# A change to a kernel

A Trainium2 kernel in raw Bass. Each change is traced through the code before it is run; then its result is given, and at the end why.

## The inputs

From the reference program:

~~~python
D_MODEL = 1024
BATCH = 1
SEQ = 1024
DEPTH = 1
DEC_BATCH = 8
DEC_SEQ = 4
PAST_LEN = 2048
PAGE_SIZE = 128
NORM_EPS = 1e-6
SSD_D_INNER = D_MODEL
SSD_HEAD_DIM = 64
SSD_N_HEADS = SSD_D_INNER // SSD_HEAD_DIM
SSD_N_GROUPS = 4
SSD_D_STATE = 128
SSD_CONV = 4
SSD_CHUNK = 128
SSD_CONV_DIM = SSD_D_INNER + 2 * SSD_N_GROUPS * SSD_D_STATE
ATT_WINDOWS = (128, 512, 2048)
ATT_DILATIONS = (1, 4, 16)
ATT_N_GROUPS = 3
ATT_HEADS = 8
ATT_HEAD_DIM = 64
ATT_WIDTH = ATT_HEADS * ATT_HEAD_DIM
ROPE_DIM = ATT_HEAD_DIM // 4
ROPE_THETA = 500000.0
MEM_LEN = 256
MEM_HEADS = 4
MEM_HEAD_DIM = 128
MEM_WIDTH = MEM_HEADS * MEM_HEAD_DIM
N_BRANCHES = 3
IN_SIZES = (SSD_D_INNER, SSD_CONV_DIM, SSD_N_HEADS, ATT_N_GROUPS * 3 * ATT_WIDTH, ATT_WIDTH, MEM_WIDTH, MEM_WIDTH, N_BRANCHES * D_MODEL)
D_IN_PROJ = sum(IN_SIZES)
NEG_INF = -1e30
kernel_name = 'hybrid_ssd_dilated_attn_decoder_step'
~~~

The reference program's inputs, by name, type and shape:

~~~text
x_prompt: float32 [1, 1024, 1024]
x_sample: float32 [8, 4, 1024]
mem_prompt: float32 [1, 256, 1024]
cache_win128_kv: float32 [8, 128, 2, 8, 64]
cache_win512_kv: float32 [8, 512, 2, 8, 64]
cache_win2048_kv: float32 [8, 2048, 2, 8, 64]
cache_mem_kv: float32 [8, 256, 2, 4, 128]
state_conv: float32 [8, 3, 2048]
state_ssm: float32 [8, 16, 64, 128]
norm_in_w: float32 [1024]
w_in: float32 [1024, 12304]
conv_w: float32 [4, 2048]
conv_b: float32 [2048]
dt_bias: float32 [16]
a_log: float32 [16]
d_skip: float32 [16]
ssd_norm_w: float32 [1024]
mem_norm_w: float32 [1024]
w_mem_kv: float32 [1024, 1024]
w_br_ssd: float32 [1024, 1024]
w_br_att: float32 [512, 1024]
w_br_mem: float32 [512, 1024]
w_out: float32 [1024, 1024]
norm_f_w: float32 [1024]
~~~

## The kernel

This version passes the check below. Parts that the changes do not touch are left out, as marked.

~~~python
from contextlib import ExitStack
import numpy as np
import concourse.bass as bass
from concourse import mybir
F32 = mybir.dt.float32
F32R = mybir.dt.float32r
ALU = mybir.AluOpType
ACT = mybir.ActivationFunctionType
AX = mybir.AxisListType.X
P = 128
D = 1024
KT8 = D // P
SEQ = 1024
NB = SEQ // P
BS, TS = 8, 4
NS = BS * TS
TOK = SEQ + NS
MEM = 256
HEADS, HD = 8, 64
AW = HEADS * HD
MH, MD = 4, 128
GROUPS = ((128, 1), (512, 4), (2048, 16))
NG = len(GROUPS)
SH, SP, SG, SN = 16, 64, 4, 128
CONV = 4
CD = D + 2 * SG * SN
C_Z, C_XBC, C_DT = 0, D, D + CD
C_QKV = C_DT + SH
C_ZATT = C_QKV + NG * 3 * AW
C_QMEM = C_ZATT + AW
C_ZMEM = C_QMEM + MH * MD
C_GATE = C_ZMEM + MH * MD
EPS = 1e-6
CW = 256
THIRD = TOK // 3
OROW = AW + 2 * HEADS
HROW = OROW // 2
HH = HEADS // 2
NFT = 48
FT_XBC, FT_GATE, FT_QMEM, FT_ZMEM = 0, 16, 40, 44
# ... lines 41 to 85 left out
CONST, CONST_AT = constants()
NCONST = CONST.shape[1]
NAMES = ['x_prompt', 'x_sample', 'mem_prompt', 'cache_win128_kv', 'cache_win512_kv', 'cache_win2048_kv',
         'cache_mem_kv', 'state_conv', 'state_ssm', 'norm_in_w', 'w_in', 'conv_w', 'conv_b', 'dt_bias', 'a_log',
         'd_skip', 'ssd_norm_w', 'mem_norm_w', 'w_mem_kv', 'w_br_ssd', 'w_br_att', 'w_br_mem', 'w_out', 'norm_f_w']
N_MEM_FILL, N_TAIL_FILL, N_SAMPLE_FILL = 8, 2, 9
PASSES = ((1, 4),)
PASS_AT = {1: 0}
def last_part(y):
    return 2 * y + 1 if y < BS // 2 else 4 * y - BS // 2 - 1
def plan():
    chunks, sched = [], []
    def chunk(kind, detail, src, col):
        chunks.append((kind, detail, src, col))
        return len(chunks) - 1
# ... lines 101 to 108 left out
    def project(n):
        kind = chunks[n][0]
        if kind in ("mk", "mv"):
# ... lines 112 to 120 left out
        return steps
    units = []
    def unit(*u):
        units.append(u)
        return len(units) - 1
    def beside(todo, fillers):
        steps = []
        for n in fillers:
            steps += [[s] for s in project(n) + [("split", n)]]
        return around(todo, steps)
    def heads_steps(qkv):
        steps, waiting = [], []
        for n in qkv:
            kind = chunks[n][0]
            for t in range(NB + 1):
                now = [waiting.pop(0)] if len(waiting) >= 3 or (kind == "v" and waiting) else []
                steps.append(now + [("tok", n, t)])
                if kind != "v" and t < NB:
                    waiting.append(("turn", n, t))
            steps.append([("split", n)])
        return steps
    def around(todo, steps):
        groups = []
        for i in range(len(todo) + 1):
            cur, old = todo[i:i + 1], todo[i - 1:i] if i else []
            groups.append([("scores", a) for a in cur] + [("ptrans", a) for a in old])
            groups.append([("softmax", a) for a in cur])
            groups.append([("pv", a) for a in old])
        return spread(groups, steps)
    def spread(groups, steps):
        out, done = [], 0
        for i, g in enumerate(groups):
            out += g
            upto = len(steps) * (i + 1) // len(groups)
            for step in steps[done:upto]:
                out += step
            done = upto
        return out
    k0, k1, v0, v1 = mem_chunks
    def row_step(i):
        return [("norm_v", i)] + [("norm_h", i - 1)] * (i >= 1) + [("norm_a", i + 1)] * (i < 10) + [("norm_l", i - 2)] * (i >= 2) + [("norm_x", i)]
    T, E, turn = (lambda n, t: ("tok", n, t)), (lambda n, t: ("mem_out", n, t)), (lambda n: ("turn", n, 0))
    L = lambda n: ("low", n)
    between = {2: [("load0", 0)], 3: [("split0", 0)], 4: [("low0", 0), ("load0", 1), T(k0, 0)], 5: [T(k0, 1), E(k0, 0), ("split0", 1)],
               6: [("low0", 1), E(k0, 1), T(k1, 0)], 7: [turn(k0), T(k1, 1), E(k1, 0)], 8: [E(k1, 1), ("turned", k0), ("split", k0)],
               9: [L(k0), ("dt_w",), T(v0, 0), turn(k1)],
               10: [("norm_h", 10), ("norm_l", 9), ("norm_l", 10), ("turned", k1), T(v0, 1), E(v0, 0), ("split", k1), L(k1), E(v0, 1)]}
    sched += [("norm_a", 0)]
    for i in range(11):
        sched += row_step(i) + between.get(i, [])
    sched += [T(v1, 0), T(v1, 1), E(v1, 0), ("split", v0), L(v0), ("dt",), E(v1, 1), ("split", v1), L(v1), ("dt_out",)]
    for n in qm + zm:
        sched += project(n) + [("split", n)]
        if n == qm[0]:
            sched.insert(len(sched) - 4, ("dt_rows",))
    fillers = []
    def take(k):
        got = []
        for _ in range(k):
            if fill_src:
                got.append(chunk(*fill_src.pop(0)))
        return got
    sched += beside([unit("mem", t) for t in range(NB)], take(N_MEM_FILL))
    todo = []
    for g in range(NG):
        for h in range(2):
            qkv = [chunk(k, (g, h), "w_in", C_QKV + g * 3 * AW + j * AW + CW * h) for j, k in enumerate("qkv")]
            if h == 0 and g in PASS_AT:
                sched.insert(len(sched) - 1, ("perm", PASS_AT[g]))
            sched += around(todo, heads_steps(qkv))
            todo = [unit("att", g, b, h) for b in range(NB)]
    sched += beside(todo, take(N_TAIL_FILL))
    sets = []
    for b in range(BS):
        for t in range(TS):
            sets += [("att", b, g, t) for g in (1, 2)]
    sets += [("att", b, 0, None) for b in range(BS)]
    sets += [("mem", b, k, None) for b in range(BS) for k in range(MEM // P)]
    values = []
    for b in range(BS):
        values += [("att", b, g, t) for t in range(TS) for g in (1, 2)] + [("att", b, 0, None)]
    values += [("mem", b, k, None) for b in range(BS) for k in range(MEM // P)]
    part_end = [9 * b + 8 for b in range(BS)] + [9 * BS + 2 * b + 1 for b in range(BS)]
    def gate_steps(k):
        steps = []
        for n in take(k):
            steps += [[s] for s in project(n) + [("split", n)]]
        return steps
    steps = gate_steps(N_SAMPLE_FILL)
# ... lines 210 to 214 left out
        side += [[("sprep", g)], []]
    group, weight = [], 0
    for n, x in enumerate(sets):
        group.append(("skey", n))
        weight += 1
        if weight >= 4:
            side.append(group)
            group, weight = [], 0
    side += [group + [("skey", len(sets))], [("ssoft", 0)], [], [], [("ssoft", 1)], [], [], [("ssoft", 2)], [], []]
    sval = []
    for n in range(len(values)):
        sval.append([("sval", n)])
        sval[-1] += [("sod", x) for x in range(2 * BS) if part_end[x] + 2 == n]
        sval[-1] += [("soT", y) for y in range(5) if part_end[last_part(y)] + 5 == n]
    side += [sum(sval[i:i + 8], []) for i in range(0, len(sval), 8)]
    sched += spread(side, steps)
    steps = gate_steps(1)
    for i, x in enumerate([[("sod", 15)], [("soT", 5)], [("sout", 2)], [], [("ssd_setup",)], [("tail",)], [("ssd_dA",)]]):
        sched += x + steps[i]
    core = []
    for c in range(NB):
        core.append([("ssd", c, 0)] + ([("ssd", c - 1, 5)] if c else []))
        core += [[("ssd", c, 1)], [("ssd", c, 2)]]
        core.append(([("ssd", c - 1, 6)] if c else []) + [("ssd", c, 3)])
        core.append([("ssd", c, 4)])
    core += [[("ssd", NB - 1, 5)], [("ssd", NB - 1, 6)], [("ssd_state",)], [("ssd", NB, 0)]]
    core += [[("ssd", NB, q)] for q in (1, 2, 3)]
    core += [[(q, b)] for b in range(BS) for q in ("ssd_sb", "ssd_sd", "ssd_so")]
    core += [[("ssd_st",)], [("ssd_sy",)]]
    core += [[("ssd", NB, q)] for q in (4, 5, 6)] + [[], []] + [[("yb", k)] for k in range(KT8)]
    n_gate, n_ya = 31, 4
    core[n_gate - 3] += [("yal", k) for k in range(3)]
    for i in range(n_ya):
        core[n_gate + i] += [("yal", k) for k in ((3, 4), (5, 6), (7,), ())[i]]
        core[n_gate + i] += [("ya", 2 * i), ("ya", 2 * i + 1)]
    sched += spread(core[:n_gate], gate_steps(len(fill_src)))
    for x in core[n_gate:n_gate + n_ya]:
        sched += x
    steps = []
    for i in range(4):
        n = chunk("p1", 2 * i, "att+mem", CW * i)
        for f in range(2):
            ft = 2 * i + f
            for br in range(2):
                for j in range(3):
                    steps.append([("p1", n, f, br, j)])
                    if j == 0 and (ft, br) != (0, 0) and ft + br < KT8:
                        steps[-1].append(("p1g", ft + br, 1 - br))
        steps.append([("split", n)])
    sched += spread(core[n_gate + n_ya:], steps)
    for i in range(4):
        n = chunk("p2", 2 * i, "w_br_ssd", CW * i)
        sched += [("p2", n, f, j) for f in range(2) for j in range(3)] + [("split", n)]
    for i in range(4):
        n = chunk("out", i, "w_out", CW * i)
        sched += [("out", n, t) for t in range(NB + 1)] + [("split", n)]
    for s in [s for s in sched if s[0] == "silu" and s[2] == 1]:
        i = sched.index(s)
        sched.insert(i + 3, sched.pop(i))
    for s in [s for s in sched if s[0] == "split" and ("low", s[1]) not in sched]:
        i = sched.index(s)
        later = [k for k in range(i + 1, min(i + 16, len(sched))) if sched[k][0] == "pv" or sched[k][0] == "ssd" and sched[k][2] == 3]
        at = (later[0] if later else i) + 1
        sched.insert(at + (sched[at][0] == "turn" if at < len(sched) else 0), ("low", s[1]))
    return chunks, sched, units, sets, values, part_end
def build_program(nc, io, outs):
    chunks, sched, units, sets, values, part_end = plan()
    n_chunks = len(chunks)
    order = {}
    kinds = {}
    for s in sched:
        order[s] = kinds.setdefault(s[0], 0)
        kinds[s[0]] += 1
    proj = {}
    for s in sched:
        if s[0] in ("tok", "feat", "p1", "p2", "out"):
            proj[s] = len(proj)
    n_act_proj = sum(s[0] in ("tok", "feat") for s in sched)
    slot_of, slot_stores, turned = {}, [], {}
    for s in sched:
        if s[0] != "tok":
            continue
        _, n, t = s
        kind, detail = chunks[n][0], chunks[n][1]
        if kind == "mv" or (kind == "v" and t < NB):
            continue
        slot_of[s] = len(slot_of)
        if kind == "mk" or kind in ("z", "za") or t == NB:
            stores = 1
        elif kind == "q":
            stores = 0
        else:
            g = detail[0]
            stores = ((t == NB - 1), (t % 2), 1)[g]
        slot_stores.append(int(stores))
    for s in sched:
        if s[0] == "turn":
            turned[s] = len(turned)
# ... lines 313 to 319 left out
    stored_before = [[0] * 4]
    for c, k in enumerate(slot_stores):
        row = list(stored_before[-1])
        row[c % 4] += k
# ... lines 324 to 333 left out
    o_use, o_count = {}, 0
    for a, u in enumerate(units):
        o_count += 1
        o_use[a] = o_count - 1
    n_mem = sum(u[0] == "mem" for u in units)
    first_att = {(g, h): n_mem + NB * (2 * g + h) for g in range(NG) for h in range(2)}
    assert all(units[first_att[g, h] + b] == ("att", g, b, h) for g, h in first_att for b in range(NB))
    def half_free(g, h):
        return n_mem if g == 0 else first_att[g - 1, h] + NB
# ... lines 343 to 351 left out
    def place_hi(u, k):
        return ((k - 1) % 6 if k < 6 else 13 - k) if u >= perm_at[0] else k
    def place_lo(u, k):
        return (k - 1) % KT8 if u >= perm_at[0] else k
    with ExitStack() as ctx:
        def sem(name):
            return ctx.enter_context(nc.semaphore(name))
        def sb(stack, name, shape, dt=F32):
            return stack.enter_context(nc.sbuf_tensor(name, shape, dt))
        def dram(name, shape):
            return nc.dram_tensor(name, shape, F32, kind="Internal").ap()
# ... lines 363 to 370 left out
        bank = [ctx.enter_context(nc.psum_tensor(f"bank{i}", [P, 512], F32)) for i in range(8)]
        con = sb(ctx, "con", [P, NCONST])
        def table(name):
            a, b = CONST_AT[name]
            return con[:, a:b]
# ... lines 376 to 439 left out
        QT = sb(area, "QT", [P, 4, SEQ])
        KTt = sb(area, "KT", [P, 4, SEQ])
        V = sb(area, "V", [P, NB, AW])
# ... lines 443 to 451 left out
        NRING = 6
# ... lines 453 to 561 left out
        def wsrc(n):
            _, _, src, col = chunks[n]
            if src == "att+mem":
                halves = [io["w_br_att"][:, col:col + CW], io["w_br_mem"][:, col:col + CW]]
            else:
                halves = [io[src][512 * i:512 * i + 512, col:col + CW] for i in range(2)]
            return [a.rearrange("(k p) n -> p k n", p=P) for a in halves]
        def token_cols(buf, k, g, b):
            if g == 2 and PASSES[PASS_AT.get(2, 0)][1] == 4:
                lo = 2 * P * (b % 4) + b // 4
                return buf[:, k, lo:lo + 2 * P - 1:2]
            return buf[:, k, P * b:P * b + P]
        def kv_rows(g, b, kv, c0, n):
            out = outs[2 + g].rearrange("a t s h d -> (a t) s (h d)")[:, kv, c0:c0 + n]
            if g == 0:
                return [(0, P, out)] if b == NB - 1 else []
            if g == 1:
                return [(0, P, out.rearrange("(i r) c -> r i c", r=4)[b // 2])] if b % 2 else []
            return [(0, P, out.rearrange("(i r) c -> r i c", r=8)[b])]
        def perm_pairs(buf, lo, hi, spare):
            steps = [(buf[:, a, :], buf[:, a + 1, :].bitcast(F32)) for a in range(lo, hi - 1)]
            return steps + [(buf[:, hi - 1, :], spare)]
        def perm_out(i, dst):
            old, new = PASSES[i]
            if old == 4 and new == 8:
                return dst[:, 0:SEQ].rearrange("p (e r n) -> p r e n", e=2, r=4)
            return dst[:, 0:SEQ].rearrange("p (r n) -> p r n", r=new if old == 1 else SEQ // old)
        def perm_in(i, src):
            old, new = PASSES[i]
            if old == 4 and new == 8:
                return src[:, 0:SEQ].rearrange("p (r n e) -> p r e n", e=2, r=4)
            return src[:, 0:SEQ].rearrange("p (n r) -> p r n", r=new if old == 1 else SEQ // old)
        def third_parts(u, j):
# ... lines 595 to 598 left out
            for r in range(4):
                a, b = max(lo, 256 * r), min(hi, 256 * r + 256)
                if a < b:
                    first = 4 * (a - 256 * r) + r
# ... lines 603 to 606 left out
        def feat_done_stores(k):
            return 16 * (k // 2)
        n_qz = 2 * MH
        def qz_stored(eng):
            for j in range(2):
                eng.wait_ge(s_fst[j], 16 * n_qz // 2)
        def kept(ft):
            return qmem[:, ft - FT_QMEM, :] if ft < FT_ZMEM else zmem[:, ft - FT_ZMEM, :]
        def norm_src(i):
            if i < 2:
                return io["mem_prompt"].rearrange("a (n p) d -> (a n) p d", p=P)[i], P
            if i < 10:
                return io["x_prompt"].rearrange("a (n p) d -> (a n) p d", p=P)[i - 2], P
            return io["x_sample"].rearrange("b t d -> (b t) d"), NS
        def norm_dst(i, hi, q):
            ks = slice(4 * q, 4 * q + 4)
            if i < 2:
                return (memTh if hi else memTl)[:, ks, P * i:P * i + P]
            n = P if i < 10 else NS
            return (hTh if hi else hTl)[:, ks, P * (i - 2):P * (i - 2) + n]
        def keys(a):
            u = units[a]
            if u[0] == "mem":
                return 2, None, 0
            _, g, b, _ = u
            if g == 2:
                return 1, "two", b
            if b == 0 or (g == 1 and b % 2 == 0):
                return 1, "diag", b
            return 2, "prev", b - 1
# ... lines 637 to 754 left out
        s_yal = sem("s_yal")
# ... lines 756 to 769 left out
        for n, (kind, b, g, t) in enumerate(sets):
# ... lines 771 to 777 left out
        def keys_evicted(eng, v):
            if on_act[v]:
                eng.wait_ge(s_skA, sum(on_act[:v + 1]))
            else:
                eng.wait_ge(s_skD, v + 1 - sum(on_act[:v + 1]))
        dt_cols = fraw_a[0:2 * SH, 3:3 + TOK]
        def fraw_of(c):
            return fraw_a if c % 2 == 0 else fraw_b
        def kv_loads(i):
            return 16 * len(range(i, 2 * len(sets), NRING))
        def v_hi(n):
            return v_high[:, n % 4, :]
        def v_lo(n):
            return v_low[:, n % 4, :] if n % 4 < 3 else v_last
        def part_bank(x):
            return bank[4 + x % 4]
        def turned_with(x):
            return x // 2 if x < BS else BS // 2 + (x - BS) // 4
        def prev_slot(b):
            return yst[:, :, :] if b % 2 else xflat[:, D:2 * D].rearrange("p (i n) -> p i n", i=8)
        def btb(b):
            return (Lflat if b % 2 == 0 else xflat)[0:NS, 512:1024]
        def sprev(b):
            return state if b % 2 == 0 else xdt
        def snew(b):
            return (Lflat[:, D:2 * D] if b % 2 == 0 else yo[:, :]).rearrange("p (i n) -> p i n", i=8)
        def ya_slot(k):
            return (yraw, acc1, acc0)[k % 3][:, :]
        def acc_of(ft):
            return (acc0, acc1)[ft % 2]
        raw_gates = [chunks[s[1]][1] + s[2] for s in sched[sched.index(("ssd_dA",)):] if s[0] == "feat" and s[3] == 2]
        gate_no, n_sig = {}, 0
        for ft in range(KT8):
# ... lines 811 to 813 left out
        for ft in range(KT8):
            n_sig += FT_GATE + ft in raw_gates
            gate_no["p2", ft] = n_sig
        def yb_slot(k):
            return (yraw2, gate2, acc2)[k % 3][:, :]
        def yst_of(c):
            return yst if c < NB else yst2
        def Lm_of(c, q):
            if c < NB:
                return Lm[:, 4 * q:4 * q + 4, :]
            return Lflat[0:NS, P * q:P * q + P].rearrange("p (h n) -> p h n", h=4)
        def D_of(c, q):
            m = P if c < NB else NS
            return bank[3 + q % 2][0:m, 0:4 * m].rearrange("p (h n) -> p h n", h=4)
# ... lines 828 to 831 left out
        def wait_row_stores(eng, s):
            for i in range(4):
                eng.wait_ge(s_row[i], 16 * stored_before[slots_before[s]][i])
            for i in range(2):
                eng.wait_ge(s_ost[i], 16 * o_stores_before[-1][i])
        def wait_part1_stores(eng):
            eng.wait_ge(s_vst, 16 * v_stores_total)
            for i in range(4):
                eng.wait_ge(s_row[i], 16 * stored_before[-1][i])
            for i in range(2):
                eng.wait_ge(s_fst[i], feat_done_stores(stored_feats["sout", 2] - 2 + 1 - i))
                eng.wait_ge(s_ost[i], 16 * o_stores_before[-1][i])
            for i in range(2):
                eng.wait_ge(s_tail[i], 16 * 16)
        def gates_stored(eng):
            for i in range(2):
                eng.wait_ge(s_fst[i], 16 * ((len(feat_no) - i + 1) // 2))
        def merge_free(eng):
            eng.wait_ge(s_pv, len(units))
        def late_free(eng):
            eng.wait_ge(s_sost, 32 * (NG + 1))
            eng.wait_ge(s_sv, len(sets))
        def last_free(eng):
            eng.wait_ge(s_tls, 16 * 9)
            for i in range(2):
                eng.wait_ge(s_est[i], 16 * BS // 2)
        block = ctx.enter_context(nc.Block())
        @block.sync
        def _(sp):
            def load_prev(b):
                src = io["state_ssm"][b].rearrange("h p n -> (h p) n").rearrange("(i q) n -> q i n", q=P)
                sp.dma_start(prev_slot(b), src).then_inc(s_eld[b % 2], 16)
            def load_gate(ft, br):
                sp.dma_start(gate1[:, br, :], featT[FT_GATE + 8 * (br + 1) + ft]).then_inc(s_g1[br], 16)
            for s in sched:
# ... lines 867 to 888 left out
                elif s[0] == "merge":
                    b = s[1]
                    if b == 0:
                        wait_row_stores(sp, s)
                        sp.wait_ge(s_pv, len(units))
                    if b >= 2:
                        sp.wait_ge(s_mgd, b - 1)
# ... lines 896 to 944 left out
                elif s[0] == "yal":
# ... lines 946 to 948 left out
                    if k >= 3:
                        sp.wait_ge(s_yal, k - 2)
                    sp.dma_start(ya_slot(k), yT[8 + k]).then_inc(s_kv[k % 3], 16)
                    if k == 3:
# ... lines 953 to 962 left out
                elif s[0] == "yb":
# ... lines 964 to 968 left out
                    if k >= 3:
                        sp.wait_ge(s_yal, KT8 + k - 2)
                    sp.dma_start(yb_slot(k), yT[k]).then_inc(s_kv[k % 3], 16)
                elif s[0] == "p2" and s[3] == 0:
                    ft = chunks[s[1]][1] + s[2]
                    if ft == 0:
                        sp.wait_ge(s_yal, KT8 + KT8)
                        for i in range(2):
                            sp.wait_ge(s_p1st[i], 16 * KT8 // 2)
# ... lines 978 to 1184 left out
        def _(act):
            nchain = [0]
            def link(ins):
                nchain[0] += 1
                ins.then_inc(s_act, 1)
                act.wait_ge(s_act, nchain[0])
            def split_hi(n):
                act.wait_ge(s_w, 32 * (n + 1))
                if n >= 2:
                    act.wait_ge(s_pj, chunk_end[n - 2])
                act.activation(w_hi[:, n % 2, :, :], w_raw[:, :, :], ACT.Copy).then_inc(s_whi, 1)
            def value_hi(n):
                q = len(sets) + n
                act.wait_ge(s_kv[q % NRING], 16 * (q // NRING + 1))
                if n >= 4:
                    act.wait_ge(s_sv, n - 3)
                act.activation(v_hi(n), kvring[:, q % NRING, :], ACT.Copy).then_inc(s_vh, 1)
            for s in sched:
# ... lines 1203 to 1415 left out
                elif s[0] == "ya":
                    k = s[1]
                    if k == 0:
                        act.wait_ge(s_pj, n_act_proj)
                    act.wait_ge(s_kv[k % 3], kv_loads(k % 3) + 16 * (k // 3 + 1))
                    act.activation(yAh[:, k, :], ya_slot(k), ACT.Copy).then_inc(s_yah, 1)
# ... lines 1422 to 1514 left out
        def _(dve):
            nchain = [0]
            def link(ins):
                nchain[0] += 1
                ins.then_inc(s_dve, 1)
                dve.wait_ge(s_dve, nchain[0])
            def split_lo(n):
                dve.wait_ge(s_whi, n + 1)
                dve.tensor_tensor(w_lo[:, n % 2, :, :], w_raw[:, :, :], w_hi[:, n % 2, :, :].bitcast(F32),
                                  ALU.subtract).then_inc(s_wlo, 1)
            def value_lo(n):
                q = len(sets) + n
                dve.wait_ge(s_vh, n + 2)
                dve.tensor_tensor(v_lo(n), kvring[:, q % NRING, :], v_hi(n).bitcast(F32), ALU.subtract).then_inc(s_vl, 1)
            zero_col = table("diag")[:, 0:1]
            where = [(g, tok) for _, g, tok in key_prod.values()]
            def sum_heads(x):
                g, tok = where[x]
                dve.wait_ge(s_km, x + 1)
                dve.tensor_reduce(sT[:, g, 8 * tok:8 * tok + 8], prod[:, x % 2, :].rearrange("p (h d) -> p h d", h=HEADS),
                                  AX, ALU.add).then_inc(s_kr, 1)
            link(dve.memset(fraw_a[:, 0:3], 0.0))
            link(dve.memset(dtv[:, P:], 0.0))
            for s in sched:
# ... lines 1539 to 1577 left out
                elif s[0] == "tok" and chunks[s[1]][0] in ("q", "k"):
# ... lines 1579 to 1593 left out
                    dve.tensor_tensor(x[:, :, 0:16], x[:, :, 0:16], tmp, ALU.add).then_inc(s_rope, 1)
                elif s[0] == "turned" or s[0] == "turn" and chunks[s[1]][0] != "mk":
                    s = ("turn", s[1], s[2] if s[0] == "turn" else 0)
                    _, n, t = s
# ... lines 1598 to 1612 left out
                elif s[0] == "perm":
# ... lines 1614 to 1616 left out
                    link(dve.tensor_copy(fstage[:, 1, :], hTl[:, 0, :].bitcast(F32)))
                    for j, (dst, src) in enumerate(perm_pairs(hTl, 0, KT8, fstage[:, 1, :])):
                        if j:
                            dve.wait_ge(s_prml, j)
# ... lines 1621 to 1623 left out
                    link(dve.tensor_copy(fwide[:, 1, :], hTw[:, 6, :].bitcast(F32)))
                    for j, (dst, src) in enumerate(perm_pairs(hTw, 6, KT8, fwide[:, 1, :])):
                        dve.wait_ge(s_prml, KT8 + j)
                        dve.tensor_copy(perm_out(s[1], dst), perm_in(s[1], src))
# ... lines 1628 to 1669 left out
                elif s[0] == "softmax":
                    a = s[1]
                    u = units[a]
                    w = keys(a)[0] * P
                    slot = a % 2
# ... lines 1675 to 1693 left out
                elif s[0] == "ptrans":
# ... lines 1695 to 1699 left out
                    dve.tensor_copy(softT[:, a % 2, 2:4, 0:kb, :],
                                    bank[6][:, 0:2 * kb * P].rearrange("p (h k n) -> p h k n", h=2, k=kb)).then_inc(s_ptD, 1)
                elif s[0] == "pv":
                    a = s[1]
                    u = units[a]
                    o = o_use[a]
                    if u[0] == "mem":
# ... lines 1707 to 1895 left out
                    dve.memset(state[:, :], 0.0).then_inc(s_s0, 1)
                elif s[0] == "ssd_dA":
                    dve.wait_ge(s_ft, 1)
                    dve.tensor_copy(sc[:, 2, 0:P], bank[6][:, 0:P])
                    dve.tensor_copy(sc[0:NS, 2, P:], bank[6][0:NS, P:144])
                    dve.tensor_copy(sc[:, 5, 0:P], bank[6][:, 256:384])
                    dve.tensor_copy(sc[0:NS, 5, P:], bank[6][0:NS, 384:400])
                    link(dve.tensor_copy(cdraw, bank[7][:, 0:64]))
                    dve.tensor_tensor(sc[:, 4, 0:P], sc[:, 5, 0:P], sc[:, 2, 0:P], ALU.subtract)
                    dve.tensor_tensor(sc[0:NS, 4, P:], sc[0:NS, 5, P:], sc[0:NS, 2, P:], ALU.subtract).then_inc(s_s0, 1)
                    dve.wait_ge(s_s0a, 4)
                    dve.tensor_tensor(sc[:, 6, 0:P], sc[:, 0, 0:P], sc[:, 4, 0:P], ALU.mult)
                    link(dve.tensor_tensor(sc[0:NS, 6, P:], sc[0:NS, 0, P:], sc[0:NS, 4, P:], ALU.mult))
                elif s[0] == "ya":
                    k = s[1]
                    dve.wait_ge(s_yah, k + 1)
                    dve.tensor_tensor(yAl[:, k, :], ya_slot(k), yAh[:, k, :].bitcast(F32), ALU.subtract).then_inc(s_yal, 1)
                elif s[0] == "yb":
                    k = s[1]
                    dve.wait_ge(s_yah, KT8 + k + 1)
                    dve.tensor_tensor(yBl[:, k, :], yb_slot(k), yBh[:, k, :].bitcast(F32), ALU.subtract).then_inc(s_yal, 1)
                elif s[0] == "p1":
                    _, n, f, br, j = s
                    ft = chunks[n][1] + f
                    u = proj[s]
                    cols = slice(THIRD * j, THIRD * j + THIRD)
                    dve.wait_ge(s_pj, u + 1)
                    dve.wait_ge(s_g1[br], 16 * (ft + 1))
                    if gate_no["p1", ft, br]:
                        dve.wait_ge(s_gs, gate_no["p1", ft, br])
                    acc1 = acc_of(ft)
                    psum = bank[u % 3][:, 0:THIRD]
                    if br == 0:
                        if ft >= 2 and j == 0:
                            dve.wait_ge(s_p1st[ft % 2], 16 * (ft // 2))
                        elif j == 0:
                            dve.wait_ge(s_yal, KT8)
                        dve.tensor_tensor(acc1[:, cols], psum, gate1[:, 0, cols], ALU.mult).then_inc(s_pjv, 1)
                    else:
                        dve.tensor_tensor(gate1[:, 1, cols], psum, gate1[:, 1, cols], ALU.mult).then_inc(s_pjv, 1)
                        dve.wait_ge(s_pjv, u - n_act_proj + 1)
                        ins = dve.tensor_tensor(acc1[:, cols], acc1[:, cols], gate1[:, 1, cols], ALU.add)
                        if j == 2:
                            ins.then_inc(s_p1, 1)
                            dve.wait_ge(s_p1, ft + 1)
                elif s[0] == "p2":
                    _, n, f, j = s
                    ft = chunks[n][1] + f
                    u = proj[s]
                    x = 3 * ft + j
                    cols = slice(THIRD * j, THIRD * j + THIRD)
                    dve.wait_ge(s_pj, u + 1)
                    dve.wait_ge(s_g2, 32 * (ft + 1))
                    dve.wait_ge(s_gs, gate_no["p2", ft])
                    if x >= 3:
                        dve.wait_ge(s_ml, x - 2)
                    dve.tensor_tensor(yraw2[:, cols], bank[u % 3][:, 0:THIRD], gate2[:, cols], ALU.mult).then_inc(s_pjv, 1)
                    dve.wait_ge(s_pjv, u - n_act_proj + 1)
                    dve.tensor_tensor(yraw2[:, cols], yraw2[:, cols], acc2[:, cols], ALU.add).then_inc(s_m, 1)
                    dve.wait_ge(s_mh, x + 1)
                    ins = dve.tensor_tensor(mTl[:, ft, cols], yraw2[:, cols], mTh[:, ft, cols].bitcast(F32), ALU.subtract).then_inc(s_ml, 1)
                elif s[0] == "ssd":
                    _, c, q = s
                    m = P if c < NB else NS
                    h0 = SH * c
                    per_head = lambda k: sc[0:m, k, h0:h0 + SH].unsqueeze(2).broadcast_to([m, SH, SP])
                    heads = lambda t: t[0:m, :].rearrange("p (h d) -> p h d", h=SH)
                    if q == 0:
                        dve.wait_ge(s_db, c + 1)
                        if c >= 1:
                            dve.wait_ge(s_dM, 4 * c)
                        up = (table("upper") if c < NB else table("upper_s"))[0:m, 0:m]
                        dve.tensor_tensor(CBm[0:m, :, 0:m], bank[6][0:m, 0:4 * m].rearrange("p (g n) -> p g n", g=SG),
# ... lines 1969 to 1985 left out
                    elif q == 3 and c == NB:
                        dve.wait_ge(s_dy, c + 1)
                        dve.wait_ge(s_xt, n_norm + c)
                        for i, o in enumerate((5, 7)):
                            ins = dve.tensor_copy(yy[0:m, 512 * i:512 * i + 512], bank[o][0:m, :])
                        ins.then_inc(s_dyp, 1)
# ... lines 1992 to 1994 left out
                    elif q == 4:
# ... lines 1996 to 2009 left out
                        if c < NB:
                            for i, o in enumerate((5, 7)):
                                ins = dve.tensor_tensor(yy[0:m, 512 * i:512 * i + 512], bank[o][0:m, :], yo[0:m, 512 * i:512 * i + 512], ALU.add)
                            ins.then_inc(s_dyp, 1)
                        else:
                            link(dve.tensor_tensor(yy[0:m, :], yy[0:m, :], yo[0:m, :], ALU.add))
                        def next_state(i):
                            if i == 0:
                                dve.wait_ge(s_pool, 2 * c + 2)
                            dve.wait_ge(s_ds, 2 * c + i + 1)
                            dve.tensor_tensor(state[:, 512 * i:512 * i + 512], state[:, 512 * i:512 * i + 512],
                                              bank[6][:, :], ALU.add).then_inc(s_dsn, 1)
# ... lines 2022 to 2031 left out
                    elif q == 5:
# ... lines 2033 to 2039 left out
                        dve.scalar_tensor_tensor(yy[0:m, :], yy[0:m, :], r, ssdw[0:m, :], ALU.mult, ALU.mult).then_inc(s_xn, 1)
                elif s[0] == "ssd_sd":
                    b = s[1]
                    if b + 1 < BS:
# ... lines 2044 to 2070 left out
        def _(pe):
            ident = table("ident")
            pe.wait_ge(s_const, 32)
            def bank_free(u):
                if u >= 3:
                    pe.wait_ge(s_pjev, u - 2)
            def three(out, xh, xl, wh, wl, nk, signal=None):
                for k in range(nk):
                    pe.matmul(out, xh(k), wh(k), start=(k == 0), stop=False)
                    pe.matmul(out, xh(k), wl(k), start=False, stop=False)
                    ins = pe.matmul(out, xl(k), wh(k), start=False, stop=(k == nk - 1))
                return ins
            def perm_done(k):
                if k < 6:
                    pe.wait_ge(s_prmh, (k - 1) % 6 + 1)
                    pe.wait_ge(s_prml, (k - 1) % KT8 + 1)
                else:
                    pe.wait_ge(s_prml, KT8 + 8 - k)
# ... lines 2089 to 2105 left out
            def sample_off(b):
                pe.wait_ge(s_ec, b + 1)
                for i in range(8):
                    ins = pe.matmul(bank[7][:, NS * i + TS * b:NS * i + TS * b + TS], sprev(b)[:, P * i:P * i + P],
                                    xcs[:, 12 + i // 2, TS * b:TS * b + TS], start=True, stop=True)
                ins.then_inc(s_eo, 1)
            started, early = set(), []
            for s in sched:
# ... lines 2114 to 2205 left out
                elif s[0] == "scores":
                    a = s[1]
                    u = units[a]
                    kb, _, b0 = keys(a)
                    if a >= 1:
# ... lines 2211 to 2229 left out
                elif s[0] == "ptrans":
                    a = s[1]
                    kb = keys(a)[0]
                    if units[a][0] == "mem":
                        pe.wait_ge(s_pn, a + 1)
                    else:
# ... lines 2236 to 2243 left out
                    ins.then_inc(s_pt, 1)
                elif s[0] == "pv":
                    a = s[1]
                    u = units[a]
                    kb, _, b0 = keys(a)
                    o = o_use[a]
# ... lines 2250 to 2270 left out
                elif s[0] == "mturn":
                    b = s[1]
                    if b == 0:
                        pe.wait_ge(s_msk, len(units))
                    if b >= 2:
                        pe.wait_ge(s_mge, b - 1)
# ... lines 2277 to 2280 left out
                elif s[0] == "sprep":
                    g = s[1]
                    pe.wait_ge(s_add, g + 1)
                    if g == 0:
                        pe.wait_ge(s_ptA, len(units))
                        pe.wait_ge(s_ptD, len(units))
                        pe.wait_ge(s_o, o_count)
                        pe.wait_ge(s_mge, NB)
# ... lines 2289 to 2311 left out
                elif s[0] == "skey":
# ... lines 2313 to 2325 left out
                    if v >= 1:
# ... lines 2327 to 2329 left out
                        for i in range(4):
                            if kind == "att":
                                out = bank[7][:, 256:512].rearrange("p (n h) -> p n h", h=HEADS)[:, TS * b:TS * b + TS, 2 * i:2 * i + 2]
                                ins = pe.matmul(out, kset[:, w % 2, i, :], qbd[:, 0, i, TS * b:TS * b + TS, :], start=True, stop=True)
# ... lines 2334 to 2358 left out
                elif s[0] == "sval":
# ... lines 2360 to 2365 left out
                    pe.wait_ge(s_vh, n + 2)
                    x = b if kind == "att" else BS + b
                    first, final = False, n == part_end[x]
                    if n == part_end[x] - (8 if kind == "att" else 1) and x >= 4:
                        pe.wait_ge(s_od, x - 3)
                    if kind == "att":
                        out = part_bank(x)[0:64, :]
                        if (g, t) == (1, 0):
# ... lines 2374 to 2379 left out
                        p = mP[:, g, b, :]
                    pe.matmul(out, p, v_hi(n), start=first, stop=False)
                    pe.wait_ge(s_vl, n + 2)
                    pe.matmul(out, p, v_lo(n), start=False, stop=final).then_inc(s_sv, 1)
                elif s[0] == "soT":
                    x = s[1]
                    pe.wait_ge(s_od, last_part(x) + 1)
                    tok = table("tok_att" if x < BS // 2 else "tok_mem")
                    w = NS // 4 if x < BS // 2 else NS // 2
                    c0 = 32 * x if x < BS // 2 else 128 + 64 * (x - BS // 2)
                    for i in range(4):
                        ins = pe.matmul(bank[3][:, c0 + w * i:c0 + w * i + w], odiag[x % 2][:, P * i:P * i + P], tok, start=True, stop=True)
                    ins.then_inc(s_oT, 1)
                    if x == 0:
                        for i in range(4):
                            ins = pe.transpose(bank[3][:, 256 + NS * i:256 + NS * i + NS], zas[0:NS, P * i:P * i + P], ident[0:NS, 0:NS])
                        ins.then_inc(s_szt, 1)
                elif s[0] == "ssd_dA":
                    pe.wait_ge(s_s0, 3)
                    pe.wait_ge(s_tle, 4)
                    pe.wait_ge(s_so, 1)
                    dA = sc[:, 1, :]
                    pe.matmul(bank[6][:, 0:P], table("upper"), dA[:, 0:P], start=True, stop=True)
                    pe.matmul(bank[6][0:NS, P:144], table("upper_s")[0:NS, :], dA[0:NS, P:], start=True, stop=True)
                    pe.matmul(bank[6][:, 256:384], table("ones"), dA[:, 0:P], start=True, stop=True)
                    pe.matmul(bank[6][0:NS, 384:400], table("same_s")[0:NS, :], dA[0:NS, P:], start=True, stop=True)
                    for i in range(8):
                        ins = pe.matmul(bank[7][:, 8 * i:8 * i + 8], yo[0:NS, P * i:P * i + P], table("same_b")[0:NS, :], start=True, stop=True)
                    ins.then_inc(s_ft, 1)
                elif s[0] in ("p1", "p2", "out"):
                    n = s[1]
                    slot = n % 2
                    u = proj[s]
                    if n not in started:
                        started.add(n)
                        pe.wait_ge(s_wlo, n + 1)
                    if s[0] == "p1" and u == n_act_proj:
                        pe.wait_ge(s_yal, KT8)
                    if s[0] == "p2" and s[2:] == (0, 0) and chunks[n][1] == 0:
                        pe.wait_ge(s_yal, KT8 + KT8)
                        pe.wait_ge(s_tle, 4)
                    if s[0] == "out" and out_no[s] == 0:
                        pe.wait_ge(s_ml, 3 * KT8)
                    if u - 3 < n_act_proj:
                        pe.wait_ge(s_pjev, u - 2)
                    else:
                        pe.wait_ge(s_pjv, u - 2 - n_act_proj)
                    if s[0] == "out":
                        t = s[2]
                        m = P if t < NB else NS
                        c0 = P * t
                        ins = three(bank[u % 3][0:m, 0:CW], lambda k: mTh[:, k, c0:c0 + m], lambda k: mTl[:, k, c0:c0 + m],
                                    lambda k: w_hi[:, slot, k, :], lambda k: w_lo[:, slot, k, :], KT8)
                    else:
                        f, j = s[2], s[-1]
                        k0 = 4 * s[3] if s[0] == "p1" else 0
                        yh, yl = (yAh, yAl) if s[0] == "p1" else (yBh, yBl)
                        ins = three(bank[u % 3][:, 0:THIRD],
                                    lambda k: w_hi[:, slot, k0 + k, P * f:P * f + P], lambda k: w_lo[:, slot, k0 + k, P * f:P * f + P],
                                    lambda k: yh[:, k0 + k, THIRD * j:THIRD * j + THIRD], lambda k: yl[:, k0 + k, THIRD * j:THIRD * j + THIRD],
                                    4 if s[0] == "p1" else KT8)
                    ins.then_inc(s_pj, 1)
                elif s[0] == "ssd":
                    _, c, q = s
                    m = P if c < NB else NS
                    h0 = SH * c
                    x = xc if c < NB else xcs
                    if q == 0:
                        pe.wait_ge(s_xc, 16 * (c + 1))
                        if c == 0:
                            pe.wait_ge(s_s0, 4)
                        else:
                            pe.wait_ge(s_dyp, c)
                            pe.wait_ge(s_dsn, 2 * min(c, NB))
                            if c == NB:
                                pe.wait_ge(s_fs, 2)
# ... lines 2456 to 2478 left out
                        def state_part(i):
                            if i == 0:
                                pe.wait_ge(s_dcb, c + 1)
                            else:
                                pe.wait_ge(s_dsn, 2 * c + 1)
                            for g in (2 * i, 2 * i + 1):
                                ins = pe.matmul(bank[6][:, 256 * (g % 2):256 * (g % 2) + 256], btok[:, P * g:P * g + P],
                                                xdec[:, 256 * g:256 * g + 256], start=True, stop=True)
                            ins.then_inc(s_ds, 1)
# ... lines 2488 to 2511 left out
                elif s[0] == "ssd_state":
# ... lines 2513 to 2516 left out
                    ins.then_inc(s_ft, 1)
                elif s[0] == "ssd_sb":
                    b = s[1]
                    pe.wait_ge(s_eld[b % 2], 16 * (b // 2 + 1))
# ... lines 2521 to 2528 left out
                    ins.then_inc(s_et, 1)
                elif s[0] == "ssd_sd":
                    b = s[1]
                    pe.wait_ge(s_eb, b + 1)
# ... lines 2533 to 2554 left out
OUTS = [(1, SEQ, D), (BS, TS, D), (1, 128, 2, HEADS, HD), (1, 512, 2, HEADS, HD), (1, SEQ, 2, HEADS, HD),
        (1, MEM, 2, MH, MD), (1, CONV - 1, CD), (1, SH, SP, SN), (BS, TS, 2, HEADS, HD), (BS, TS, 2, HEADS, HD),
        (BS, TS, 2, HEADS, HD), (BS, CONV - 1, CD), (BS, SH, SP, SN)]
def kernel(**inputs):
    import concourse.bacc as bacc
    from concourse.bass_utils import run_bass_kernel_spmd
    nc = bacc.Bacc("TRN2", target_bir_lowering=False, num_devices=1)
    arrays = {f"in_{name}": np.ascontiguousarray(inputs[name]) for name in NAMES}
    arrays["in_const"] = CONST
    io = {name[3:]: nc.dram_tensor(name, a.shape, mybir.dt.from_np(a.dtype), kind="ExternalInput").ap()
          for name, a in arrays.items()}
    outs = [nc.dram_tensor(f"out_{i}", shape, F32, kind="ExternalOutput").ap() for i, shape in enumerate(OUTS)]
    build_program(nc, io, outs)
    r = run_bass_kernel_spmd(nc, [arrays], core_ids=[0])
    return tuple(r.results[0][f"out_{i}"] for i in range(len(OUTS)))
~~~

## The check

Each version is built for the chip and then run in the instruction-level simulator with its race detector on. The run must end, and the outputs must be finite and agree with the reference within bounds. A version can fail by a data race, a semaphore race, a deadlock, NaN or inf, wrong values, a read of memory that it has not written, or a refusal by the build. The simulator fills memory that was never written with NaN and refuses most reads of bytes that still belong to an earlier tile. The race detector takes semaphore waits and drains, with what follows from them, as order. Queue order serves between TensorE's matmuls and transposes, except in the row-tile case below; on another engine it does not order a compute instruction's write after an earlier compute instruction's read, whatever the distance. It also counts as data races, when nothing orders them, two engines on one PSUM bank and 32-partition quadrant, reads included; two matmuls from different row tiles of one tiling mode into one bank and quadrant; and two Pool instructions in which different Q7 cores both read or both write the same 16 partitions, the cores being counted from each operand's start partition. A wait on an engine's compute instruction covers its earlier compute instructions. Most reads of SBUF or PSUM bytes last written under another tensor's name are refused, padding included.

## Change 1, to the kernel above

~~~diff
--- before.py
+++ after.py
@@ -248,8 +248,6 @@
         core[n_gate + i] += [("yal", k) for k in ((3, 4), (5, 6), (7,), ())[i]]
         core[n_gate + i] += [("ya", 2 * i), ("ya", 2 * i + 1)]
     sched += spread(core[:n_gate], gate_steps(len(fill_src)))
-    for x in core[n_gate:n_gate + n_ya]:
-        sched += x
     steps = []
     for i in range(4):
         n = chunk("p1", 2 * i, "att+mem", CW * i)
@@ -261,7 +259,20 @@
                     if j == 0 and (ft, br) != (0, 0) and ft + br < KT8:
                         steps[-1].append(("p1g", ft + br, 1 - br))
         steps.append([("split", n)])
-    sched += spread(core[n_gate + n_ya:], steps)
+    def fill(k):
+        out = []
+        while steps and (k or steps[0][0][0] == "split"):
+            k -= steps[0][0][0] != "split"
+            out += steps.pop(0)
+        return out
+    for i, x in enumerate(core[n_gate:n_gate + n_ya]):
+        sched += x + fill((0, 0, 1, 2)[i])
+    for x in core[n_gate + n_ya:-16]:
+        kind = x[0][0]
+        sched += x + fill(0 if kind == "ssd_sd" else 1)
+    for x, k in zip(core[-16:], (1, 1, 1, 2, 2, 1, 1) + (2, 1) * 4):
+        sched += x + fill(k)
+    sched += sum(steps, [])
     for i in range(4):
         n = chunk("p2", 2 * i, "w_br_ssd", CW * i)
         sched += [("p2", n, f, j) for f in range(2) for j in range(3)] + [("split", n)]
@@ -273,7 +284,7 @@
         sched.insert(i + 3, sched.pop(i))
     for s in [s for s in sched if s[0] == "split" and ("low", s[1]) not in sched]:
         i = sched.index(s)
-        later = [k for k in range(i + 1, min(i + 16, len(sched))) if sched[k][0] == "pv" or sched[k][0] == "ssd" and sched[k][2] == 3]
+        later = [k for k in range(i + 1, min(i + 16, len(sched))) if sched[k][0] == "pv" and units[sched[k][1]][0] == "att" or sched[k][0] == "ssd" and sched[k][2] == 3]
         at = (later[0] if later else i) + 1
         sched.insert(at + (sched[at][0] == "turn" if at < len(sched) else 0), ("low", s[1]))
     return chunks, sched, units, sets, values, part_end
@@ -1929,7 +1940,7 @@
                         if ft >= 2 and j == 0:
                             dve.wait_ge(s_p1st[ft % 2], 16 * (ft // 2))
                         elif j == 0:
-                            dve.wait_ge(s_yal, KT8)
+                            dve.wait_ge(s_yal, KT8 - 2 if ft == 0 else KT8)
                         dve.tensor_tensor(acc1[:, cols], psum, gate1[:, 0, cols], ALU.mult).then_inc(s_pjv, 1)
                     else:
                         dve.tensor_tensor(gate1[:, 1, cols], psum, gate1[:, 1, cols], ALU.mult).then_inc(s_pjv, 1)
@@ -2413,7 +2424,9 @@
                     if n not in started:
                         started.add(n)
                         pe.wait_ge(s_wlo, n + 1)
-                    if s[0] == "p1" and u == n_act_proj:
+                    if s[0] == "p1" and s[2:] == (0, 0, 0) and chunks[n][1] == 0:
+                        pe.wait_ge(s_yal, 4)
+                    if s[0] == "p1" and s[2:] == (0, 1, 0) and chunks[n][1] == 0:
                         pe.wait_ge(s_yal, KT8)
                     if s[0] == "p2" and s[2:] == (0, 0) and chunks[n][1] == 0:
                         pe.wait_ge(s_yal, KT8 + KT8)
~~~

### Trace

1. Hunks in order.
 - Hunk 1 (plan): the loop appending `core[n_gate:n_gate + n_ya]` whole, before the p1 steps, is removed.
 - Hunk 2 (plan): `spread(core[n_gate + n_ya:], steps)` becomes a helper `fill(k)` and three loops that interleave p1 steps (banks 0 to 2, `acc0`/`acc1`, `gate1`) with the ya, ssd and yb steps. The remaining p1 steps follow in `sum(steps, [])`.
 - Hunk 3 (plan): a `low` moves behind a `pv` only when its unit is `"att"`.
 - Hunk 4 (DVE): the `s_yal` wait before `acc_of(0)` goes from 8 to 6.
 - Hunk 5 (PE): the single wait `s_yal >= 8` becomes 4 at (f, br, j) = (0, 0, 0) and 8 at (0, 1, 0), for the first p1 chunk.

2. Hunk 1: do the ya steps still appear, and before their consumers? `n_gate, n_ya = 31, 4`, so `core[31:35]` carries ya 0,1 / 2,3 / 4,5 / 6,7. Hunk 2 walks the same slice with fill counts (0, 0, 1, 2). The first p1 step therefore follows ya 4,5, two more follow ya 6,7, and (0, 1, 0) comes after `core[35]`. All eight ya remain. The gate projections stay in `spread(core[:n_gate], ...)`, so every `feat` still precedes p1 and `n_act_proj` is still the first p1 index in `proj`.

3. `fill` by hand: `while steps and (k or steps[0][0][0] == "split")`. A p1 step spends one; a split is emitted free, even at k = 0. For chunk 0 twelve p1 steps pass and then its split goes out. `k` never turns negative, since a p1 step enters the loop only with k nonzero. Steps left over are appended at the end, so no p1 step is lost.

4. The lengths of the core slices. Eight chunks give 5 entries each: 40. `[5], [6], ssd_state, (ssd, 8, 0)` bring 44, q = 1, 2, 3 bring 47, and the 24 sb/sd/so entries bring 71 (indices 47 to 70). `ssd_st`, `ssd_sy`: 73. q = 4, 5, 6: 76. Two empty lists: 78. Eight yb: 86.
 The middle loop takes `core[35:70]`; each of those entries is non-empty, so `x[0][0]` is legal there.
 `core[-16:]` is indices 70 to 85: `("ssd_so", 7)`, `ssd_st`, `ssd_sy`, q 4, q 5, q 6, `[]`, `[]`, yb 0 to yb 7. That is 1 + 2 + 3 + 2 + 8 = 16 entries.

5. The other argument of that zip: `(1, 1, 1, 2, 2, 1, 1) + (2, 1) * 4`. Multiplication binds first, so it is 7 + 8 = 15 numbers. Does Python's `zip` pad or stop? It stops at the shorter argument. Pairing runs: `ssd_so` 7 with 1, `ssd_st` 1, `ssd_sy` 1, q 4 with 2, q 5 with 2, q 6 with 1, first `[]` with 1, second `[]` with 2, yb 0 with 1, yb 1 with 2, yb 2 with 1, yb 3 with 2, yb 4 with 1, yb 5 with 2, yb 6 with 1. The fifteenth pair is yb 6. Entry 85, `[("yb", 7)]`, is never appended to `sched`.

6. Is `("yb", 7)` put in elsewhere? The only creator is `[[("yb", k)] for k in range(KT8)]` inside `core`, and the text from there to the end of `plan` is printed in full. `sum(steps, [])` holds only p1, p1g and split. Every engine walks `for s in sched`, so no engine issues yb 7.

7. What the missing step does to `s_yal`. Printed increments are one per DVE `ya` (8) and one per DVE `yb`: `...ALU.subtract).then_inc(s_yal, 1)`. With yb 0 to 6 the total is 8 + 7 = 15.
 PE at the first p2 step runs `pe.wait_ge(s_yal, KT8 + KT8)`, which is 16. SP at p2 with ft = 0 waits `sp.wait_ge(s_yal, KT8 + KT8)`, again 16. Could another increment raise it? Within the printed code `s_yal` belongs to those two DVE branches; the p2 branch of DVE increments `s_pjv`, `s_m`, `s_ml`, and waits `s_pj >= u + 1`, which PE cannot give. PE stops at 16 against 15, DVE stops behind it, and no later step can supply the unit.

8. Might an earlier fault show first? Hunk 4: `acc_of(0)` is `acc0`, and `ya_slot(k)` is `acc0` for k = 2 and 5 only. `s_yal >= 6` means ya 5 is done on DVE, which itself waited `s_yah >= 6`, so the ACT copy of slot 5 and its load are complete too. `acc1` holds k = 1, 4, 7; its first p1 use, ft = 1, still waits 8. This closes.

9. Hunk 5: br = 0 has `k0 = 0` and `nk` 4, reading `yAh`/`yAl` rows 0 to 3. `s_yal >= 4` covers ya 0 to 3 on DVE, hence the ACT halves through `s_yah`. br = 1 reads rows 4 to 7 and waits 8 at its first step; later p1 steps follow on the PE queue. SP: `yal` k = 3 to 7 wait `s_yal >= k - 2`, at most 5, which does not hang on any p1 step. ACT and DVE reach ya 6,7 after p1 (0, 0, 0), which needs only ya 0 to 5, so no cycle arises here.

10. PSUM banks: p1 writes `bank[u % 3]`, banks 0 to 2, and waits `s_pjev` or `s_pjv` for index u - 3. Printed ssd work uses banks 3 to 7 (`D_of` 3 and 4, `bank[5]`, `bank[6]`, `bank[7]`). The interleaving adds no shared bank among the printed lines.

11. Hunk 3: `units[sched[k][1]][0]` indexes with the integer of a `pv`, legal in `plan`. A `low` for the memory units now stands right after its split. `split_lo` waits `s_whi >= n + 1`, produced by the ACT split at that point, whose own waits are on the chunk's load (`s_w`) and on an earlier chunk's end. No cycle is visible. The `split`-handling and `yb` lines on SP and ACT are partly left out, but none of them can add a schedule entry.

12. Weighing. Hunks 3, 4 and 5 close on the printed waits. Hunk 2's zip is one number short and drops yb 7 on every schedule. The operand row `yBh[:, 7]`/`yBl[:, 7]` would be unwritten by yb, but PE is held before any p2 matmul reads it, so the hang is met ahead of a bad read or wrong values. The forecast is that the run stops with PE and SP waiting for `s_yal` 16 while it stays at 15.

Verdict before the run: it deadlocks (chance of passing: 3 in 100).

### Result

The version deadlocked.

~~~text
DeadlockException: Deadlock detected!
simulate(): machine quiescent with 13 timeline(s) still parked — deadlock:
  Core 0: PE is stuck at I-23042 (EventSemaphore, just before kernel.py:2090): s_yal (Sem253) is 15 and must be >= 16. Everything found on this core that adds to it has run; DVE I-8868 (TensorTensor, kernel.py:1927) is the last in program order.
  Core 0: SP is stuck at I-795 (EventSemaphore, just before kernel.py:991): s_yal (Sem253) is 15 and must be >= 16. Everything found on this core that adds to it has run; DVE I-8868 (TensorTensor, kernel.py:1927) is the last in program order.
  Core 0: ACT is stuck at I-4499 (Activation, kernel.py:1513): s_g2 (Sem206) is 0 and must be >=
~~~

## Trying a fix

Steps 5 to 7 found it: PE and SP both report `s_yal` at 15 against 16, the increment missing because the 15-number `zip` tuple drops `("yb", 7)`. ACT's `s_g2` line, cut after `>=`, likely follows SP. A sixteenth count restores the entry without reordering the steps that ran.

~~~diff
--- before.py
+++ after.py
@@ -271,5 +271,5 @@
         kind = x[0][0]
         sched += x + fill(0 if kind == "ssd_sd" else 1)
-    for x, k in zip(core[-16:], (1, 1, 1, 2, 2, 1, 1) + (2, 1) * 4):
+    for x, k in zip(core[-16:], (1, 1, 1, 2, 2, 1, 1) + (2, 1) * 4 + (2,)):
         sched += x + fill(k)
     sched += sum(steps, [])
~~~

Sixteen counts now meet sixteen entries, so yb 7 runs and `s_yal` reaches 16. Of 48 p1 steps, 30 precede the tail and its counts through yb 4 take the last 18, so the new 2 moves none. The order before yb 7 is kept. The risk left is a fault in p2 or out, which the deadlock hid, or in left-out yb lines; both phases are otherwise unchanged, so a pass is likely. Chance of passing: 90 in 100.

The patched version passed the check.

The run confirms that one more count is enough: yb 7 returns and the p2 and out phases complete in the check; the patched version was not run on a chip. The patch cures the fault and gives up no overlap. The added 2 only extends the tuple, since no p1 step is left by then. Hunks 3 to 5 passed together with hunk 2, so none is proven alone. The cause's word on ACT was an inference, marked as likely, and the risk that the forecast named in left-out yb lines did not show in the check.

## Why change 1 failed

The deciding lines are in the code: a wait for more than all the issued increments add up to never opens. Before the change, `spread` protected these lines: `out += g` ran for each group, and `upto` reached `len(steps)` at the last one, so with at least one group, as here, neither list could lose an entry, whatever their lengths.

A chip would hang too: the Trainium skill's page on debugging hangs lists unsatisfiable semaphore waits as a cause. No chip run is shown.

The trace in hindsight. Step 5 decided it by counting 15 numbers against 16 entries, and step 7 carried the loss on to `s_yal`. Both hold on a recount.

The patched version still contains the changes of hunks 3 to 5, and it passed, so the doubts weighed in steps 8, 9 and 11 are settled for the simulator. The unwritten row 7 of `yBh`/`yBl` named in step 12 is absent there, since yb 7 is issued. Steps 10 and 11 rested partly on left-out lines, as step 11 said for `split` and `yb` on SP and ACT.

To carry over. When a schedule slice is zipped with a hand-written tuple of pacing counts, count both lengths: a short tuple silently drops the last steps. Then compare the increments left with the constants in the waits, here `KT8 + KT8`.
